# A change to a kernel

A Trainium2 kernel in Tile. Each change is traced through the code before it is run; then its result is given, and at the end why.

## The inputs

From the reference program:

~~~python
D_MODEL = 1024
BATCH = 1
SEQ = 512
DEPTH = 1
DEC_BATCH = 1
DEC_SEQ = 64
PAST_LEN = 512
CHUNK = 64
N_HEADS = 16
KV_HEADS = 4
HEAD_DIM = 64
GROUP = N_HEADS // KV_HEADS
WINDOW = 128
N_WIN_CHUNKS = WINDOW // CHUNK
BAND = WINDOW + CHUNK
CONV_W = 31
D_CONV = D_MODEL
D_FF = ((8 * D_MODEL // 3 + 255) // 256) * 256
NUM_BUCKETS = 32
MAX_DISTANCE = 128
EPS = 1e-6
NEG = -1e30
Q_W = N_HEADS * HEAD_DIM
KV_W = KV_HEADS * HEAD_DIM
IN_W = Q_W + 2 * KV_W + 2 * D_CONV + 2 * D_MODEL
kernel_name = "chunk_causal_hybrid_swa_conformer_step"
_drawn_inputs = setup_inputs
def setup_inputs(seed: int = 0) -> dict:
    key = jax.random.key(seed)
    ks = jax.random.split(key, 32)
    f32 = jnp.float32
    nrm = lambda k, s, sc: jax.random.normal(k, s, f32) * sc
    return {
        "x_prompt": nrm(ks[0], (BATCH, SEQ, D_MODEL), 1.0),
        "x_sample": nrm(ks[1], (DEC_BATCH, DEC_SEQ, D_MODEL), 1.0),
        "cache_k": nrm(ks[2], (DEPTH, DEC_BATCH, WINDOW, KV_HEADS, HEAD_DIM), 1.0),
        "cache_v": nrm(ks[3], (DEPTH, DEC_BATCH, WINDOW, KV_HEADS, HEAD_DIM), 1.0),
        "cache_conv": nrm(ks[4], (DEPTH, DEC_BATCH, CONV_W - 1, D_CONV), 0.5),
        "c_prompt": nrm(ks[5], (BATCH, D_MODEL), 1.0),
        "c_sample": nrm(ks[6], (DEC_BATCH, D_MODEL), 1.0),
        "rel_table": nrm(ks[7], (NUM_BUCKETS, N_HEADS), 0.5),
        "w_ada": nrm(ks[8], (DEPTH, D_MODEL, 6 * D_MODEL), 0.5 * D_MODEL ** -0.5),
        "b_ada": nrm(ks[9], (DEPTH, 6 * D_MODEL), 0.01),
        "norm1_g": 1.0 + nrm(ks[10], (DEPTH, D_MODEL), 0.02),
        "norm2_g": 1.0 + nrm(ks[11], (DEPTH, D_MODEL), 0.02),
        "w_in": nrm(ks[12], (DEPTH, D_MODEL, IN_W), D_MODEL ** -0.5),
        "sink": nrm(ks[13], (DEPTH, N_HEADS), 0.5),
        "w_attn_out": nrm(ks[14], (DEPTH, Q_W, D_MODEL), Q_W ** -0.5),
        "dw_w": nrm(ks[15], (DEPTH, CONV_W, D_CONV), CONV_W ** -0.5),
        "dw_b": nrm(ks[16], (DEPTH, D_CONV), 0.01),
        "conv_ln_g": 1.0 + nrm(ks[17], (DEPTH, D_CONV), 0.02),
        "conv_ln_b": nrm(ks[18], (DEPTH, D_CONV), 0.01),
        "w_conv_out": nrm(ks[19], (DEPTH, D_CONV, D_MODEL), D_CONV ** -0.5),
        "w_out": nrm(ks[20], (DEPTH, D_MODEL, D_MODEL), D_MODEL ** -0.5),
        "w_ffn_up": nrm(ks[21], (DEPTH, D_MODEL, 2 * D_FF), D_MODEL ** -0.5),
        "w_ffn_down": nrm(ks[22], (DEPTH, D_FF, D_MODEL), D_FF ** -0.5),
        "final_g": 1.0 + nrm(ks[23], (D_MODEL,), 0.02),
    }
def setup_inputs(seed=0):
    import zlib
    import numpy as np
    out = dict(_drawn_inputs(seed))
    spreads = {}
    factors = {'rel_table': 5.102,
     'b_ada': 3.868,
     'norm1_g': 2.773,
     'norm2_g': 8.0,
     'sink': 64.0,
     'dw_b': 8.0,
     'conv_ln_g': 23.231,
     'conv_ln_b': 46.683,
     'final_g': 8.078}
    for name, (base, spread) in spreads.items():
        noise = np.random.default_rng([zlib.crc32(name.encode()), seed]).standard_normal(out[name].shape)
        drawn = base * np.exp(spread * noise) if base else spread * noise
        out[name] = __import__('jax').numpy.asarray(drawn.astype(out[name].dtype))
    for name, factor in factors.items():
        out[name] = (out[name] * factor).astype(out[name].dtype)
    return out
~~~

## The kernel

This version passes the check below. Parts that the changes do not touch are left out, as marked.

~~~python
import math
from contextlib import ExitStack
import numpy as np
import concourse.bass as bass
import concourse.tile as tile
from concourse import mybir
from concourse._compat import with_exitstack
from concourse.masks import make_identity
F32 = mybir.dt.float32
BF16 = mybir.dt.bfloat16
F32R = mybir.dt.float32r
AF = mybir.ActivationFunctionType
ALU = mybir.AluOpType
PSUM = bass.MemoryType.PSUM
DRAM = bass.MemoryType.DRAM
P = 128
D = 1024
KT = D // P
NS = 64
NP = 512
NT = NS + NP
CA = 320
CB = NT - CA
HALF = ((0, CA), (CA, NT))
SEG = (((0, NS, 1), (NS, CA, 0)), ((CA, NT, 0),))
HB = NT // 2
HALF2 = ((0, HB), (HB, NT))
SEG2 = (((0, NS, 1), (NS, HB, 0)), ((HB, NT, 0),))
NCH = NT // 64
DFF = 2816
FT = DFF // P
CW = 31
HIST = CW - 1
ZW = HIST + NS + HIST + NP
YW = NT + HIST
EPS = 1e-6
WINDOW = 128
BAND = WINDOW + 64
NB_KEYS = WINDOW + NT
NBLK = NB_KEYS // 64
V_N1, V_N2, V_NF, V_LG, V_LB, V_DB, V_BA, V_DW, V_SK, V_CT = 0, 8, 16, 24, 32, 40, 48, 96, 344, 352
V_W = 368
SH1, SC1, GT1, SH2, SC2, GT2 = 0, 8, 16, 24, 32, 40
N_EARLY = 4
SIDE = 5
LOADS = (0, -1, 1, 2, 3, -2, 4, 5, 6, 7)
ROW_SH = (0, 6)
ROW_AT = 4
COL_SH = tuple(k for k in range(KT) if k not in ROW_SH)
ENG = mybir.EngineType
TAPS = (2, 1, 1)
EARLY, LESS = 8, 2
FCH = ((0, 8), (8, 16), (16, 22))
N_PRE = 8
S_ORDER = (1, 6, 2, 5, 7, 3, 4)
LO_V = ((6, 7), (6, 5, 7, 3))
H2_FROM = 3
ROWS, ROWS_AT = 6, 3
N_GLU = [("g", i) if s == 0 else ("a", i) for i in range(8) for s in range(2)]
N_P0 = [("v", 0), ("k", 0)] + [("q", i) for i in range(4)]
N_P1 = [("v", 1), ("k", 1)] + [("q", 4 + i) for i in range(4)]
N_GA = [("ga", i) for i in range(8)]
N_GB = [("gb", i) for i in range(8)]
N_IN = N_GLU + N_P0 + N_P1 + N_GB[:N_EARLY] + N_GA + N_GB[N_EARLY:]
@with_exitstack
def layer_kernel(ctx: ExitStack, tc: tile.TileContext, a):
    nc = tc.nc
    cp = ctx.enter_context(tc.tile_pool(name="cp", bufs=1))
    ps = ctx.enter_context(tc.tile_pool(name="ps", bufs=1, space=PSUM))
    dr = ctx.enter_context(tc.tile_pool(name="dr", bufs=1, space=DRAM))
    def sb(shape, tag, dt=F32, bufs=1):
        return cp.tile(shape, dt, tag=tag, name=tag, bufs=bufs)
    def bank(tag):
        return ps.tile([P, 512], F32, tag=tag, name=tag)
    def bank2(tag):
        return ps.tile([P, 2, 512], F32, tag=tag, name=tag)
    vec = sb([P, V_W], "vec")
    nc.sync.dma_start(out=vec, in_=a["vec"])
    one = sb([P, P], "one")
    nc.vector.memset(one, 1.0)
    crow = []
    for g in range(2):
        t = sb([P, D], f"kv{2 + g}")
        (nc.vector if g else nc.gpsimd).memset(t, 0.0)
        nc.sync.dma_start(out=t[0:1], in_=a["crow"][:, D * g : D * g + D])
        crow.append(t)
    ident = sb([P, P], "ident")
    make_identity(nc, ident)
    ones = sb([P, P], "ones")
    nc.vector.memset(ones, 1.0 / D)
    one1 = sb([1, P], "one1")
    nc.vector.memset(one1, 1.0)
# ... lines 93 to 97 left out
    nc.vector.memset(epsc, EPS)
    def rstd_rows(out, sqs, n, mk, whole=True):
        c = {CA: 80, CB: 128, HB: 96}[n]
        m = n // c
        st = out[:c, 504 : 504 + m]
        rs = sb([P, 4], "rs", bufs=2)[:c, :m]
        dgs = []
        def zero():
            nc.tensor.matmul(st, lhsT=one1[:, :c], rhs=zc[0:1].to_broadcast([1, m]), start=True, stop=False)
        def add(sq, last):
            for j in range(m):
                nc.tensor.matmul(
                    st[:, j : j + 1], lhsT=sq[:, j * c : j * c + c], rhs=ones[:, 0:1], start=False, stop=last and j == m - 1
                )
        def root():
            nc.scalar.activation(out=rs, in_=st, func=AF.Sqrt, bias=epsc[:c])
            nc.vector.reciprocal(out=rs, in_=rs)
            dg = mk()[:c, :n].rearrange("p (j x) -> p j x", x=c)
            dgs.append(dg)
            for j in range(m):
                if j % 2:
                    nc.scalar.activation(out=dg[:, j], in_=ident[:c, :c], func=AF.Copy, scale=rs[:, j : j + 1])
                else:
                    nc.vector.tensor_scalar(out=dg[:, j], in0=ident[:c, :c], scalar1=rs[:, j : j + 1], scalar2=None, op0=ALU.mult)
        def spread():
            for j in range(m):
                nc.tensor.matmul(out[:, j * c : j * c + c], lhsT=one[:c], rhs=dgs[0][:, j], start=True, stop=True)
            return out[:, :n]
        zero()
        if not whole:
            return add, root, spread
        for i, sq in enumerate(sqs):
            add(sq, i == len(sqs) - 1)
        root()
        return spread()
    def to_psum(cbs, g, tag):
        t = bank2(tag).rearrange("p a b -> p (a b)")
        nc.scalar.copy(out=t, in_=cbs[g])
        cbs[g] = t
    def shift_split(x, o, hi, lo, f, h):
        for s0, s1, g in SEG[h]:
            xs = x[:, s0 - o : s1 - o]
            nc.scalar.activation(out=hi[:, s0:s1], in_=xs, func=AF.Identity, bias=ada[:, f, g : g + 1])
            nc.vector.scalar_tensor_tensor(
                out=lo[:, s0:s1], in0=xs, scalar=ada[:, f, g : g + 1], in1=hi[:, s0:s1].bitcast(F32),
                op0=ALU.add, op1=ALU.subtract,
            )
    def vcol(o, i):
        return vec[:, o + i : o + i + 1]
    ada = sb([P, 48, 2], "ada")
    sc_a = sb([P, 2, KT, 2], "sc_a")
    chunks = []
    for j in range(len(N_IN)):
        chunks.append((("in", j), a["w_in"][j], KT))
    chunks += [(("ao", n), a["w_ao"][n], KT) for n in range(8)]
    chunks += [(("co", n), a["w_co"][n], KT) for n in range(8)]
    chunks += [(("wo", n), a["w_o"][n], KT) for n in range(8)]
    units = []
    for i, (key, _, nk) in enumerate(chunks):
        for k0 in range(0, nk, 4):
            units.append((i, key, k0, min(4, nk - k0), None))
    def add_chunk(key, src, nk, split=True):
        chunks.append((key, src, nk))
        if split:
            for k0 in range(0, nk, 4):
                units.append((len(chunks) - 1, key, k0, min(4, nk - k0), None))
    oldest = {}
    def add_pair(i):
        for x, kind in enumerate("gu"):
            add_chunk(("f" + kind, i), a["w_up"][2 * i + x], KT, False)
        c = len(chunks) - 1
        for m in S_ORDER:
            if i < N_PRE and m < 3:
                continue
            oldest[len(units)] = c if m == 4 else c - 1
            units.append((c, ("st", i, m), 0, 4, (c, m)))
    pre0 = len(chunks)
    for i in range(N_PRE):
        add_chunk(("pre", i), a["w_up"][2 * i], KT, False)
    first_two = [x for i in range(N_PRE + 1) for x in ((i, 1), (i - 1, 2)) if 0 <= x[0] < N_PRE]
    for i, m in first_two:
        oldest[len(units)] = pre0 + max(0, i - (m == 1))
        units.append((pre0 + i, ("st", i, m), 0, 4, (pre0 + i + 1, m)))
    for c, (f0, f1) in enumerate(FCH):
        for i in range(f0, f1):
            add_pair(i)
        for h in range(2 if c == len(FCH) - 1 else 1):
            for n in range(8):
                add_chunk(("fd", n, c, h), a["w_dn"][n][:, f0:f1], f1 - f0)
    units[: 2 * SIDE] = units[0 : 2 * SIDE : 2] + units[1 : 2 * SIDE : 2]
    last_unit = {u[1]: j for j, u in enumerate(units)}
    raws, split = {}, {}
    state = {"raw": 0, "unit": 0}
    RAW, SPL = 4, 4
    hold = {}
    def load_raw():
        i = state["raw"]
        key, src, nk = chunks[i]
        t = sb([P, KT, P], "wraw", bufs=RAW)
        nc.sync.dma_start(out=t[:, :nk], in_=src)
        raws[i] = t
        state["raw"] = i + 1
    sums = {}
    def pair_source(c, m):
        if m in (1, 2):
            return raws[c - 1][:, 4 * m - 4 : 4 * m]
        if m == 4:
            return raws[c][:, 4:8]
        g0, g1, u0, u1 = (raws[c - 1 + x // 2][:, 4 * (x % 2) : 4 * (x % 2) + 4] for x in range(4))
        def total(op, x, y):
            t = pair_sum()
            op(out=t, in0=x, in1=y)
            return t
        if m == 6:
            sums[c, 5] = total(nc.vector.tensor_add, u0, u1)
            sums[c, 6] = total(nc.vector.tensor_sub, sums[c, 5], g0)
        elif m == 7:
            sums[c, 7] = total(nc.vector.tensor_sub, g0, u0)
        elif m == 3:
            sums[c, 3] = total(nc.vector.tensor_sub, g1, sums[c, 6])
        return sums[c, m]
    n_sum = [0]
    def pair_sum():
        n_sum[0] += 1
        return ft([P, 4, P], f"wx{n_sum[0] % 4}")
    def split_unit():
        i, key, k0, n, pair = units[state["unit"]]
        while state["raw"] <= i:
            load_raw()
        src = pair_source(*pair) if pair else raws[i][:, k0 : k0 + n]
        where = hold.get((key, k0))
        if where is None:
            hi = sb([P, 4, P], "whi", F32R, bufs=SPL)[:, :n]
            lo = sb([P, 4, P], "wlo", F32R, bufs=SPL)[:, :n]
        else:
            hi, lo = where()
        nc.scalar.copy(out=hi, in_=src)
        last = key[0] == "fd" and key[2] == len(FCH) - 1
        eng = nc.vector if last or (pair and pair[1] in LO_V[key[1] >= FCH[0][1]]) else nc.gpsimd
        eng.tensor_sub(out=lo, in0=src, in1=hi.bitcast(F32))
        split[key, k0] = (hi, lo)
        state["unit"] += 1
    def weights(key, ahead=2):
        while state["unit"] <= min(len(units) - 1, last_unit[key] + ahead):
            split_unit()
        most = units[last_unit[key]][0] + 1 + RAW
        if state["unit"] < len(units):
            most = min(most, oldest.get(state["unit"], units[state["unit"]][0]) + RAW)
        while state["raw"] < min(len(chunks), most):
            load_raw()
        def w(k, whole=False):
            hi, lo = split[key, k // 4 * 4]
            return hi.rearrange("p k n -> p (k n)") if whole else (hi[:, k % 4], lo[:, k % 4])
        return w
    def mm3(out, w, k, xh, xl, first, last, again=False):
        hi, lo = w(k)
        nc.tensor.matmul(out, lhsT=hi, rhs=xh, start=first, stop=False, skip_group_check=again)
        nc.tensor.matmul(out, lhsT=hi, rhs=xl, start=False, stop=False, skip_group_check=again)
        nc.tensor.matmul(out, lhsT=lo, rhs=xh, start=False, stop=last, skip_group_check=again)
    mmtags = {"l": ["m0", "m1"], "i": 0}
    def mmbank():
        l = mmtags["l"]
        mmtags["i"] += 1
        return bank(l[mmtags["i"] % len(l)])
    def gemm(key, xs, halves=(0, 1)):
        out = []
        for h in halves:
            w = weights(key, 1 + h)
            b = mmbank()
            n = HALF[h][1] - HALF[h][0]
            for k in range(KT):
                xh, xl = xs(k, h)
                mm3(b[:, :n], w, k, xh, xl, k == 0, k == KT - 1)
            out.append(b[:, :n])
        return out
    with tc.tile_pool(name="sp", bufs=1) as sp:
        def st(shape, tag, dt=F32, bufs=1):
            return sp.tile(shape, dt, tag=tag, name=tag, bufs=bufs)
        wat = {}
        def load_wat(k):
            if k % 4 < 2:
                q = sb([P, 2, D], f"qa{2 + k % 4}")
                t = [q[:, 0], q[:, 1].rearrange("p (i n) -> p i n", n=P)]
            else:
# ... lines 282 to 289 left out
        def load_first(k0):
            for i in range(SIDE):
                nc.sync.dma_start(out=raws[i][:, k0 : k0 + 4], in_=a["w_in"][i][:, k0 : k0 + 4])
        def in_pair(tags):
            return tuple(sb([P, 4, P], t, F32R) for t in tags)
        def in_kv(j):
            t = sb([P, 2, 4, P], f"kv{j}", F32R)
            return t[:, 0], t[:, 1]
        for i in range(SIDE):
            raws[i] = sb([P, KT, P], "wraw", bufs=RAW) if i < 3 else st([P, KT, P], f"wraw{i}")
            if i < 4:
                hold[chunks[i][0], 4] = lambda i=i: in_kv(4 + i)
            else:
                hold[chunks[i][0], 0] = lambda: in_pair(("z4", "z5"))
                hold[chunks[i][0], 4] = lambda: in_pair(("z6", "z7"))
        state["raw"] = SIDE
        xt = []
        for q in range(2):
            t = sb([P, 4, NT], f"qa{q}")
            for j in range(4):
                nc.sync.dma_start(out=t[:, j], in_=a["xT"][:, 4 * q + j])
# ... lines 311 to 316 left out
        FULL = ((0, NS, 1), (NS, NT, 0))
        cdram = dr.tile([2, D], F32, tag="cdram", name="cdram")
# ... lines 319 to 328 left out
        def ada_cols(out, wt, cbt, dumps, gs=(0, 1)):
            for g in gs:
                nc.vector.scalar_tensor_tensor(
                    out=dumps[g], in0=wt, scalar=1.0, in1=cbt[g], op0=ALU.mult, op1=ALU.mult,
                    accum_out=out[:, g : g + 1],
                )
        def scales(which, src, bias, norm, k0, k1):
            for k in range(k0, k1):
                nc.vector.scalar_tensor_tensor(
                    out=sc_a[:, which, k], in0=src[:, k], scalar=bias[:, k : k + 1],
                    in1=vcol(norm, k).to_broadcast([P, 2]), op0=ALU.add, op1=ALU.mult,
                )
        def ada_col(k):
            if k in ROW_SH:
                return
            for i in range(KT):
                nc.tensor.matmul(
                    cols[:, 2 * k : 2 * k + 2], lhsT=wat[k][1][:, i], rhs=ct[:, i], start=i == 0, stop=i == KT - 1
                )
        def make_t(k):
            for s0, s1, g in FULL:
                nc.vector.scalar_tensor_tensor(
                    out=xt[k][:, s0:s1], in0=xt[k][:, s0:s1], scalar=sc_a[:, 0, k, g : g + 1],
                    in1=rstd[:, s0:s1], op0=ALU.mult, op1=ALU.mult,
                )
        def shift(k):
            f = SH1 + k
            src = cols[:, 2 * k : 2 * k + 2]
            if k in ROW_SH:
                src = ada[:, f]
                if k == 0:
                    ada_cols(src, wat[k][1], cbs, dumps)
            if k == 0:
                nc.vector.tensor_scalar_add(out=ada[:, f], in0=src, scalar1=vcol(V_BA, f))
            else:
                nc.scalar.activation(out=ada[:, f], in_=src, func=AF.Identity, bias=vcol(V_BA, f))
        def scale(k):
            if k == 0:
                nc.vector.tensor_scalar(
                    out=sc_a[:, 0, k], in0=sc1[:, k], scalar1=vcol(V_N1, k), scalar2=bsn[:, k : k + 1],
                    op0=ALU.mult, op1=ALU.add,
                )
                return
            nc.scalar.activation(
                out=sc_a[:, 0, k], in_=sc1[:, k], func=AF.Identity, scale=vcol(V_N1, k), bias=bsn[:, k : k + 1]
            )
        def row(k, g):
            if k < KT:
                ada_cols(sc1[:, k], wat[k][0], cbs, dumps, (g,))
# ... lines 378 to 394 left out
        def kpass(k, i):
            first, last = k == 0 and i == 0, k == KT - 1 and i == 2
            for h, (c0, c1) in enumerate(HALF):
                for t in range(SIDE):
                    if accs[t][h] is None:
                        continue
                    w = split[chunks[t][0], k // 4 * 4][1 if i == 1 else 0][:, k % 4]
                    x = hl[k] if i == 2 else hh[k]
                    nc.tensor.matmul(
                        accs[t][h], lhsT=w, rhs=x[:, c0:c1], start=first and h == 0, stop=last and (h == 0 or t % 2 == 1)
                    )
        with tc.manual_schedule(engines={ENG.PE, ENG.DVE, ENG.Activation, ENG.Pool}):
# ... lines 407 to 411 left out
            def broadcast(g):
                t = bank2("cva" if g else "sa")
                for j in range(2):
                    nc.tensor.matmul(
                        t[:, j], lhsT=one, rhs=crow[g][:, 512 * j : 512 * j + 512], start=True, stop=True
                    )
                nc.scalar.activation(out=cb[:, g], in_=t.rearrange("p a b -> p (a b)"), func=AF.Silu)
# ... lines 419 to 439 left out
            def keep_up(n):
                for _ in range(n):
                    nc.tensor.matmul(idle, lhsT=zr.to_broadcast([P, P]), rhs=zr.to_broadcast([P, 512]), start=True, stop=True)
            keep_up(6)
            parts_ = [rstd_rows(outs[h], None, c1 - c0, lambda h=h: sb([P, CA], f"gbr{1 - h}" if h else "lsum"), False) for h, (c0, c1) in enumerate(HALF)]
# ... lines 445 to 481 left out
    def hx(k, h):
        c0, c1 = HALF[h]
        return hh[k][:, c0:c1], hl[k][:, c0:c1]
# ... lines 485 to 492 left out
    ap_ = mid.enter_context(tc.tile_pool(name="ap", bufs=1))
    def at(shape, tag, dt=F32, bufs=1):
        return ap_.tile(shape, dt, tag=tag, name=tag, bufs=bufs)
    Z_P = 2 * HIST + NS
    sgs = {}
    def evac_g(h, b):
        c0, c1 = HALF[h]
        if h == 0:
            sgs[0] = at([P, NT], "sv")
        nc.scalar.activation(out=sgs[0][:, c0:c1], in_=b, func=AF.Sigmoid)
    def evac_a(i, h, b):
        z, s = zt[i], sgs[0]
        if h == 0:
            nc.vector.tensor_mul(out=z[:, HIST : HIST + NS], in0=b[:, :NS], in1=s[:, :NS])
            nc.vector.tensor_mul(out=z[:, Z_P : Z_P + CA - NS], in0=b[:, NS:CA], in1=s[:, NS:CA])
            nc.gpsimd.tensor_copy(out=ncv[:, i, 1], in_=z[:, NS : NS + HIST])
        else:
            nc.vector.tensor_mul(out=z[:, Z_P + CA - NS : ZW], in0=b, in1=s[:, CA:NT])
            nc.gpsimd.tensor_copy(out=ncv[:, i, 0], in_=z[:, ZW - HIST : ZW])
            if i:
                pending.append(i)
    pending, active = [], []
    cvtags = {"l": ["cva", "sa"]}
    def run_bg(n, first=None):
        for x in range(n):
            while pending and len(active) < len(cvtags["l"]):
# ... lines 519 to 534 left out
    def conv_done(i, acc):
        nc.scalar.copy(out=zt[i][:, 0:NS], in_=acc[:, 0:NS])
        nc.scalar.copy(out=zt[i][:, NS:NT], in_=acc[:, NS + HIST : YW])
        done.append(i)
        if len(done) == 2:
            ln["sum"] = sb([P, NT], "lsum")
            nc.gpsimd.tensor_add(out=ln["sum"], in0=zt[done[0]][:, :NT], in1=zt[i][:, :NT])
        elif len(done) > 2:
            nc.gpsimd.tensor_add(out=ln["sum"], in0=ln["sum"], in1=zt[i][:, :NT])
    ln = {}
    def conv_tap(i, j, tag):
        if j == 0:
            cvt[i] = bank2(tag)
        acc = cvt[i].rearrange("p a b -> p (a b)")[:, :YW]
        src = zt[i][:, j : j + YW]
        w = vcol(V_DW, i * CW + j)
        if j == 0:
            nc.vector.tensor_scalar(out=acc, in0=src, scalar1=w, scalar2=vcol(V_DB, i), op0=ALU.mult, op1=ALU.add)
        else:
            nc.vector.scalar_tensor_tensor(out=acc, in0=src, scalar=w, in1=acc, op0=ALU.mult, op1=ALU.add)
        if j == CW - 1:
            conv_done(i, acc)
    pbg = []
    def run_pbg(n):
        for _ in range(min(n, len(pbg))):
            pbg.pop(0)()
    def pool_tap(i, j):
        src = zt[i][:, j : j + YW]
        w = vcol(V_DW, i * CW + j)
        if j == 0:
            cvt[i] = sb([P, YW], "gbr0")
            nc.scalar.activation(out=cvt[i], in_=src, func=AF.Identity, scale=w, bias=vcol(V_DB, i))
            return
        t = at([P, YW], ("ph", "pl")[j % 2])
        nc.scalar.activation(out=t, in_=src, func=AF.Copy, scale=w)
        nc.gpsimd.tensor_add(out=cvt[i], in0=cvt[i], in1=t)
        if j == CW - 1:
            conv_done(i, cvt[i])
# ... lines 573 to 580 left out
    rbd = dr.tile([16, 64 * 255], F32, tag="rbd", name="rbd")
# ... lines 582 to 594 left out
    def proj(kind, i, halves=(0, 1)):
        for h in halves:
            products(kind, i, h)()
# ... lines 598 to 626 left out
    def gbs(i):
        return 4 + (i // 2 + 2) % 4
# ... lines 629 to 644 left out
    def load_bias(p):
        out = []
        for u in range(2):
            t = at([P, 2, BAND], f"bias{u}", bufs=2)
            for i in range(2):
                for s in range(2):
                    hd = (2 * p + s) * 4 + 2 * u + i
                    src = rbd[hd, 63 : 63 + 254 * 64].rearrange("(q r) -> q r", r=254)[:, :BAND]
                    nc.sync.dma_start(out=t[64 * i : 64 * i + 64, s], in_=src)
            out.append(t)
        return out
# ... lines 656 to 668 left out
    def put_k(p, src, c0):
        n = src.shape[-1]
        for s in range(2):
            r = slice(64 * s, 64 * s + 64)
            dst = kh[p][r, s, c0 : c0 + n]
            nc.scalar.copy(out=dst, in_=src[r])
            nc.vector.tensor_sub(out=kl[p][r, s, c0 : c0 + n], in0=src[r], in1=dst.bitcast(F32))
    def put_v(p, src, b0, n, compact=False):
        for s in range(2):
            r = slice(64 * s, 64 * s + 64)
            x = src[r] if compact else src[r, :, 64 * s : 64 * s + 64]
            dst = vh[p][r, b0 : b0 + n, 64 * s : 64 * s + 64]
            nc.scalar.copy(out=dst, in_=x)
            nc.vector.tensor_sub(out=vl[p][r, b0 : b0 + n, 64 * s : 64 * s + 64], in0=x, in1=dst.bitcast(F32))
    def evac_kv_out(t, p, h, b):
        if h == 0:
            nc.scalar.copy(out=t[:, p, 0:64], in_=b[:, 0:64])
        else:
            nc.scalar.copy(out=t[:, p, 64:192], in_=b[:, CB - 128 : CB])
    def evac_k(p, h, b):
        put_k(p, b, WINDOW + HALF[h][0])
        evac_kv_out(ko, p, h, b)
    vds = {}
    def evac_v(p, h, b):
# ... lines 693 to 695 left out
        c0, c1 = HALF[h][0] // 64, HALF[h][1] // 64
# ... lines 697 to 701 left out
        for c in range(c0, c1, 4):
            late.append(lambda wait=False, c=c, n=min(4, c1 - c): turn_v(p, vd, c, n, wait))
    late = []
    def turn_v(p, vd, c, n, wait):
        t = bank("s3")
        for x in range(n):
            nc.tensor.transpose(t[:, x * P : (x + 1) * P], vd[:, c + x].rearrange("p a b -> p (a b)"), ident)
        put = lambda: put_v(p, t[:, : n * P].rearrange("p (c x) -> p c x", x=P), 2 + c, n)
        return put if wait else put()
    def evac_q(j, h, b):
        p, i = j // 4, j % 4
        c0, c1 = HALF[h]
        src = b.rearrange("p (c t) -> p c t", t=64)
        dh = qh[p][:, c0 // 64 : c1 // 64, i]
        nc.scalar.activation(out=dh, in_=src, func=AF.Copy, scale=-0.125)
        nc.vector.scalar_tensor_tensor(
            out=ql[p][:, c0 // 64 : c1 // 64, i], in0=src, scalar=-0.125, in1=dh.bitcast(F32),
            op0=ALU.mult, op1=ALU.subtract,
        )
    def chunk_range(ch):
        b0 = 0 if ch == 0 else max(3, ch)
        j0 = 0 if ch <= 0 else max(0, 3 - ch)
        return b0, j0
    biases, sps, probs, pts = {}, {}, {}, {}
    def scores(p, ch, u):
        b0, j0 = chunk_range(ch)
# ... lines 728 to 752 left out
    def normalise(p, ch, u):
        _, j0 = chunk_range(ch)
        e, den = probs[u]
        pn = at([P, 3, 2, 64], "pn", bufs=2)
        nc.vector.reciprocal(out=den, in_=den)
        for x in range(2):
            nc.gpsimd.tensor_scalar(
                out=pn[:, j0:3, x], in0=e[:, x, j0 * 64 : BAND].rearrange("p (j t) -> p j t", t=64),
                scalar1=den[:, x : x + 1], scalar2=0.0, op0=ALU.mult, op1=ALU.add,
            )
        probs[u] = pn
    def transposes(p, ch, u):
        _, j0 = chunk_range(ch)
        if u == 0:
            pts[0] = bank2("sa").rearrange("p a b -> p (a b)")[:, : 3 * 256].rearrange("p (j u x) -> p j u x", u=2, x=P)
        for j in range(j0, 3):
            nc.tensor.transpose(pts[0][:, j, u], probs[u][:, j].rearrange("p a b -> p (a b)"), ident)
    def parts(ch):
        _, j0 = chunk_range(ch)
        pt = pts[0]
        ph = at([P, 3, 2, P], "ph", F32R)
        pl = at([P, 3, 2, P], "pl", F32R)
        nc.scalar.copy(out=ph[:, j0:3], in_=pt[:, j0:3])
        nc.vector.tensor_sub(out=pl[:, j0:3], in0=pt[:, j0:3], in1=ph[:, j0:3].bitcast(F32))
        return ph, pl
    def values(p, ch, ph, pl):
        b0, j0 = chunk_range(ch)
# ... lines 780 to 787 left out
        src = o.rearrange("p (i t) -> p i t", t=64)
        nc.scalar.copy(out=qh[p][:, ch], in_=src)
# ... lines 790 to 813 left out
    with tc.manual_schedule(engines={ENG.PE, ENG.DVE, ENG.Activation, ENG.Pool}):
# ... lines 815 to 845 left out
        for i in range(8):
            g = sigs[i // 2][:, i % 2]
            nc.scalar.activation(out=g, in_=g, func=AF.Sigmoid)
    nc.sync.dma_start(out=a["o_k"], in_=ko)
    nc.sync.dma_start(out=a["o_v"], in_=vo)
    nc.sync.dma_start(out=a["o_conv"], in_=ncv)
    run_pbg(len(pbg))
    mid.close()
    with tc.tile_pool(name="lp", bufs=1) as lp:
        def lt(shape, tag, dt=F32, bufs=1):
            return lp.tile(shape, dt, tag=tag, name=tag, bufs=bufs)
# ... lines 857 to 861 left out
        ada_todo = []
        for j, f in enumerate([GT1 + k for k in range(8)] + [SH2 + k for k in range(8)] + [SC2 + k for k in range(8)]):
            ada_todo.append((KT + len(ROW_SH) + j, f))
        def ada_bg(wait=None):
            j, f = ada_todo.pop(0)
            t = lt([P, D], "wat2", bufs=2)
            if wait is not None:
                nc.vector.tensor_copy(out=t[:, 0:1], in_=wait[:, 0:1])
            nc.sync.dma_start(out=t, in_=a["w_ada_n"][j])
            ada_cols(ada[:, f], t, cbs, [dump2, dump2])
            nc.vector.tensor_scalar_add(out=ada[:, f], in0=ada[:, f], scalar1=vcol(V_BA, f))
        mmtags["l"] = ["m0", "m1", "s2", "s3"]
        def ln_mean():
            mu = bank2("sa")
            for h, (c0, c1) in enumerate(HALF):
                nc.tensor.matmul(mu[:, h, : c1 - c0], lhsT=ones, rhs=ln["sum"][:, c0:c1], start=True, stop=True)
            ln["mu"] = mu
        def ln_center(i):
            for h, (c0, c1) in enumerate(HALF):
                nc.vector.tensor_sub(out=zt[i][:, c0:c1], in0=zt[i][:, c0:c1], in1=ln["mu"][:, h, : c1 - c0])
            tag = {0: "lsum", 4: "gbr1", 5: "gbr2", 7: "gbr0"}.get(i)
            q = sb([P, NT], tag) if tag else lt([P, NT], "ltmp", bufs=2)
            nc.scalar.activation(out=q, in_=zt[i][:, :NT], func=AF.Square)
            if i in (0, 4):
                ln.setdefault("sq", []).append(q)
            else:
                (nc.gpsimd if i > 4 else nc.vector).tensor_add(out=ln["sq"][-1], in0=ln["sq"][-1], in1=q)
            if i == 7:
                nc.gpsimd.tensor_add(out=ln["sq"][0], in0=ln["sq"][0], in1=ln["sq"].pop())
        def ln_rstd():
            var = bank2("cva")
            ln["r"] = [
                rstd_rows(var[:, h], [t[:, c0:c1] for t in ln["sq"]], c1 - c0, lambda: lt([P, NT], "ltmp", bufs=2))
                for h, (c0, c1) in enumerate(HALF)
            ]
        ch_, cl_ = [None] * 8, [None] * 8
        def ln_out(i):
            ch_[i], cl_[i] = sb([P, NT], f"h{i}", F32R), sb([P, NT], f"h{8 + i}", F32R)
            z = zt[i][:, :NT]
            for h, (c0, c1) in enumerate(HALF):
                nc.vector.tensor_mul(out=z[:, c0:c1], in0=z[:, c0:c1], in1=ln["r"][h])
            g = lt([P, NT], "ltmp", bufs=2)
            nc.scalar.activation(out=g, in_=z, func=AF.Sigmoid, scale=vcol(V_LG, i), bias=vcol(V_LB, i))
            nc.vector.tensor_scalar(out=z, in0=z, scalar1=vcol(V_LG, i), scalar2=vcol(V_LB, i), op0=ALU.mult, op1=ALU.add)
            nc.vector.tensor_mul(out=g, in0=g, in1=z)
            nc.scalar.copy(out=ch_[i], in_=g)
            nc.vector.tensor_sub(out=cl_[i], in0=g, in1=ch_[i].bitcast(F32))
        def att(k, h):
            p, i = k // 4, k % 4
            c0, c1 = HALF[h]
            return qh[p][:, c0 // 64 : c1 // 64, i], ql[p][:, c0 // 64 : c1 // 64, i]
# ... lines 913 to 919 left out
        ln_rstd()
        to_psum(cbs, 0, "sa")
        for _ in range(ROWS):
            ada_bg()
        for n in range(8):
            b = gemm(("ao", n), att)
            g = sigs[n // 2][:, n % 2]
            for h, (c0, c1) in enumerate(HALF):
                nc.vector.tensor_mul(out=g[:, c0:c1], in0=b[h], in1=g[:, c0:c1])
            ln_out(n)
        for i in range(8):
            if len(ada_todo) > 16:
                ada_bg(zt[ROWS_AT] if i < 2 else None)
        def cx(k, h):
            c0, c1 = HALF[h]
            return ch_[k][:, c0:c1], cl_[k][:, c0:c1]
        mq = [sb([P, 4, NT], f"qa{i}", F32R) for i in range(4)]
        mh = [mq[k // 4][:, k % 4] for k in range(8)]
        ml = [mq[2 + k // 4][:, k % 4] for k in range(8)]
        def in_kv(j, part):
            if part == 0:
                kvw[j] = [sb([P, 2, 4, P], f"kv{2 * j + x}", F32R) for x in range(2)]
            return kvw[j][0][:, part], kvw[j][1][:, part]
        kvw = {}
        for j in range(4):
            for part in range(2):
                hold[("wo", 2 + j), 4 * part] = lambda j=j, part=part: in_kv(j, part)
        to_psum(cbs, 1, "cva")
        for n in range(8):
            b = gemm(("co", n), cx)
            ya = sigs[n // 2][:, n % 2]
            g = sigs[gbs(n)][:, n % 2]
            for h, (c0, c1) in enumerate(HALF):
                nc.vector.tensor_mul(out=g[:, c0:c1], in0=b[h], in1=g[:, c0:c1])
                m = lt([P, CA], "ltmp", bufs=2)
                nc.vector.tensor_add(out=m[:, : c1 - c0], in0=ya[:, c0:c1], in1=g[:, c0:c1])
                nc.scalar.copy(out=mh[n][:, c0:c1], in_=m[:, : c1 - c0])
                nc.vector.tensor_sub(out=ml[n][:, c0:c1], in0=m[:, : c1 - c0], in1=mh[n][:, c0:c1].bitcast(F32))
            for _ in range(2):
                if ada_todo:
                    ada_bg()
        scales(1, ada[:, SC2 : SC2 + 8], one[:, 0:8], V_N2, 0, 8)
    fp = ctx.enter_context(tc.tile_pool(name="fp", bufs=1))
    def ft(shape, tag, dt=F32, bufs=1):
        if tag.startswith("gbr"):
            return sb(shape, tag, dt)
        return fp.tile(shape, dt, tag=tag, name=tag, bufs=bufs)
    def tt():
        return ft([P, HB], "t", bufs=12)
    xtags = ["wx0", "wx1", "wx2", "wx3", "gbr0", "gbr1", "gbr2", "f21"]
    for j in range(2):
        for part in range(2):
            tg = xtags[4 * j + 2 * part : 4 * j + 2 * part + 2]
            hold[("wo", 6 + j), 4 * part] = lambda tg=tg: tuple(ft([P, 4, P], t, F32R) for t in tg)
    x1 = []
    for k in range(8):
        t = sb([P, NT], f"z{k}")
        nc.sync.dma_start(out=t, in_=a["xT"][:, k])
        x1.append(t)
    def mx(k, h):
        c0, c1 = HALF2[h]
        return mh[k][:, c0:c1], ml[k][:, c0:c1]
    def residual(n, h, b, kind, ssq=None):
        c0, c1 = HALF2[h]
        for s0, s1, g in SEG2[h]:
            nc.vector.scalar_tensor_tensor(
                out=x1[n][:, s0:s1], in0=b[:, s0 - c0 : s1 - c0], scalar=ada[:, kind + n, g : g + 1],
                in1=x1[n][:, s0:s1], op0=ALU.mult, op1=ALU.add,
            )
        if ssq is None:
            return
        q = sb([P, CA], ("ko", "vo")[h])[:, :HB] if n == 0 else tt()
        nc.scalar.activation(out=q, in_=x1[n][:, c0:c1], func=AF.Square)
        if n % 7 == 0:
            ssq.append(q)
        else:
            nc.gpsimd.tensor_add(out=ssq[0], in0=ssq[0], in1=q)
    def half_rstd(h, ssq, tag):
        return rstd_rows(bank(tag), ssq, HB, lambda: sb([P, CA], "lsum"))
    def product(out, w, xs, n, first=True):
        for k in range(n):
            mm3(out, w, k, *xs(k), first and k == 0, k == n - 1, not first)
    half = lambda t: (t[:, :HB], t[:, HB:])
    parts_of = {}
    for j in range(4):
        for m, i in ((1, j), (2, 4 + j), (6, 8 + j), (5, 12 + j)):
            parts_of[m, j] = half(sb([P, NT], f"h{i}", F32R))
    for x, m in enumerate((7, 3, 4)):
        for j in range(4):
            if j % 2 == 0:
                kvt = sb([P, 4, HB], f"kv{2 * x + j // 2}", F32R)
            parts_of[m, j] = (kvt[:, 2 * (j % 2)], kvt[:, 2 * (j % 2) + 1])
    n_part = [0]
    def make_parts(m, j, src):
        hi, lo = parts_of[m, j]
        nc.scalar.copy(out=hi, in_=src)
        (nc.gpsimd if m in (7, 4) else nc.vector).tensor_sub(out=lo, in0=src, in1=hi.bitcast(F32))
    def make_h2(k, h, r, x):
        c0, c1 = HALF2[h]
        for s0, s1, g in SEG2[h]:
            nc.vector.scalar_tensor_tensor(
                out=x[:, s0 - c0 : s1 - c0], in0=x1[k][:, s0:s1], scalar=sc_a[:, 1, k, g : g + 1],
                in1=r[:, s0 - c0 : s1 - c0], op0=ALU.mult, op1=ALU.mult,
            )
        for s0, s1, g in SEG2[h]:
            xs = x[:, s0 - c0 : s1 - c0]
            nc.scalar.activation(out=xs, in_=xs, func=AF.Identity, bias=ada[:, SH2 + k, g : g + 1])
    def wo(n, h):
        w = weights(("wo", n), 1 + h)
        b = mmbank()[:, :HB]
        product(b, w, lambda k: mx(k, h), KT)
        return b
    mmtags["l"] = ["m0", "m1", "s2", "s3"]
    r2, ssqs = [None, None], [[], []]
    b0 = ft([P, 8, HB], "b0")
    for n in range(8):
        residual(n, 0, wo(n, 0), GT1, ssqs[0])
    for n in range(8):
        residual(n, 1, wo(n, 1), GT1, ssqs[1])
        if n == H2_FROM - 1:
            r2[0] = half_rstd(0, ssqs[0], "cva")
        if n >= H2_FROM:
            k = n - H2_FROM
            make_h2(k, 0, r2[0], b0[:, k])
            make_parts(1 + k // 4, k % 4, b0[:, k])
    r2[1] = half_rstd(1, ssqs[1], "sa")
    for k in range(8 - H2_FROM, 8):
        make_h2(k, 0, r2[0], b0[:, k])
        make_parts(1 + k // 4, k % 4, b0[:, k])
    def st_product(out, i, m, first, ahead=2):
        product(out, weights(("st", i, m), ahead), lambda j: parts_of[m, j], 4, first)
    early = {}
    ones_ = [sb([P, 4, HB], f"kv{6 + x}") for x in range(2)]
    for i, m in first_two:
        if m == 1:
            early[i] = [bank(("m0", "m1", "s2", "s3")[i % 4])[:, :HB], ones_[i // 4][:, i % 4]]
        bk, t = early[i]
        st_product(bk, i, m, m == 1)
        if m == 1:
            nc.scalar.copy(out=t, in_=bk)
        else:
            early[i] = t, tt()
            nc.scalar.activation(out=early[i][1], in_=bk, func=AF.Silu)
    b1 = [sb([P, 8, HB], f"qa{x}") for x in (1, 3)]
    h01, h11 = (lambda j: b1[0][:, j]), (lambda j: b1[1][:, j])
    t1, t2 = (lambda j: b1[0][:, 4 + j]), (lambda j: b1[1][:, 4 + j])
    for j in range(4):
        make_h2(j, 1, r2[1], h01(j))
        make_h2(4 + j, 1, r2[1], h11(j))
        nc.vector.tensor_sub(out=t1(j), in0=h01(j), in1=b0[:, j])
        nc.vector.tensor_sub(out=t2(j), in0=h11(j), in1=t1(j))
        make_parts(6, j, t2(j))
    for j in range(4):
        make_parts(5, j, t1(j))
    for j in range(4):
        nc.vector.tensor_sub(out=h01(j), in0=h11(j), in1=h01(j))
        make_parts(7, j, h01(j))
    for j in range(4):
        make_parts(3, j, h11(j))
    for j in range(4):
        nc.vector.tensor_sub(out=t2(j), in0=b0[:, 4 + j], in1=t2(j))
        make_parts(4, j, t2(j))
    cb3 = {}
    def gate_start():
        for g in range(2):
            cb3[g] = sb([P, KT, P], "wraw", bufs=RAW).rearrange("p k n -> p (k n)")
            nc.sync.dma_start(out=cb3[g], in_=cdram[g].partition_broadcast(P))
            to_psum(cb3, g, ("cva", "sa")[g])
    dump3 = sb([P, D], "lsum", BF16)
    def gate_row(k):
        t = sb([P, KT, P], "wraw", bufs=RAW).rearrange("p k n -> p (k n)")
        nc.sync.dma_start(out=t, in_=a["w_ada_n"][KT + len(ROW_SH) + 24 + k])
        ada_cols(ada[:, GT2 + k], t, cb3, [dump3, dump3])
        nc.vector.tensor_scalar_add(out=ada[:, GT2 + k], in0=ada[:, GT2 + k], scalar1=vcol(V_BA, GT2 + k))
    acts = {}
    def up(i):
        c1, c6, c5, c7 = (bank(t)[:, :HB] for t in ("m0", "m1", "s2", "s3"))
        def six():
            st_product(c6, i, 6, True)
        if i < N_PRE:
            u, sil = early[i]
            six()
        else:
            u, sil = tt(), tt()
            st_product(c1, i, 1, True)
            nc.scalar.copy(out=u, in_=c1)
            six()
            st_product(c1, i, 2, False)
            nc.scalar.activation(out=sil, in_=c1, func=AF.Silu)
        x = i % 8
        if x % 4 == 0:
            fq[:] = [sb([P, 4, NT], f"qa{x // 4 + 2 * y}", F32R) for y in range(2)]
        acts[i] = hi, lo = fq[0][:, x % 4], fq[1][:, x % 4]
        def act(t, bk, s):
            s0, s1 = HALF2[t]
            nc.vector.tensor_mul(out=bk, in0=bk, in1=s)
            nc.scalar.copy(out=hi[:, s0:s1], in_=bk)
            nc.vector.tensor_sub(out=lo[:, s0:s1], in0=bk, in1=hi[:, s0:s1].bitcast(F32))
        nc.vector.tensor_add(out=u, in0=c6, in1=u)
        st_product(c5, i, 5, True)
        v = tt()
        nc.vector.tensor_add(out=v, in0=c5, in1=u)
        st_product(c7, i, 7, True)
        nc.vector.tensor_add(out=v, in0=c7, in1=v)
        st_product(c5, i, 3, False)
        nc.vector.tensor_add(out=c5, in0=c5, in1=u)
        nc.scalar.activation(out=c5, in_=c5, func=AF.Silu)
        st_product(c7, i, 4, False)
        act(1, c5, v)
        nc.vector.tensor_add(out=c7, in0=c7, in1=u)
        act(0, c7, sil)
    fq = [None, None]
    n_dn = [0]
    def down(out, n, c, h, k0=0, k1=None, wh=0):
        f0, f1 = FCH[c]
        k1 = f1 - f0 if k1 is None else k1
        w = weights(("fd", n, c, wh), 2)
        s0, s1 = HALF2[h]
        for k in range(k0, k1):
            hi, lo = acts[f0 + k]
            mm3(out, w, k, hi[:, s0:s1], lo[:, s0:s1], k == 0, k == f1 - f0 - 1)
    for c in range(len(FCH) - 1):
        for i in range(*FCH[c]):
            up(i)
        mmtags["i"] = 3
        if c == 0:
            yt = [ft([P, 8, HB], "b0"), *(sb([P, 4, HB], f"kv{6 + x}") for x in range(2))]
            ysum = [[yt[0][:, n] for n in range(8)], [yt[1 + n // 4][:, n % 4] for n in range(8)]]
            gate_start()
        for n in range(8):
            for h in range(2):
                b = mmbank()[:, :HB]
                down(b, n, c, h)
                if c == 0:
                    nc.scalar.copy(out=ysum[h][n], in_=b)
                else:
                    nc.vector.tensor_add(out=ysum[h][n], in0=b, in1=ysum[h][n])
                    residual(n, h, ysum[h][n], GT2)
            if c == 0:
                gate_row(n)
    c = len(FCH) - 1
    for i in range(*FCH[c]):
        up(i)
    mmtags["i"] = 3
    ssqs = [[], []]
    for n in range(8):
        b = mmbank()[:, :HB]
        down(b, n, c, 0)
        residual(n, 0, b, GT2, ssqs[0])
    rst = [rstd_rows(bank(("cva", "sa")[h]), None, HB, lambda: tt(), False) for h in range(2)]
    def stats(h, i):
        rst[h][0](ssqs[h][i], i == 1)
    for n in range(7):
        b = mmbank()[:, :HB]
        down(b, n, c, 1, wh=1)
        residual(n, 1, b, GT2, ssqs[1])
        if n == 0:
            stats(0, 0)
            stats(0, 1)
            rst[0][1]()
        if n == 1:
            r = rst[0][2]()
            for k in range(8):
                nc.vector.scalar_tensor_tensor(
                    out=x1[k][:, :HB], in0=x1[k][:, :HB], scalar=vcol(V_NF, k), in1=r, op0=ALU.mult, op1=ALU.mult,
                )
                nc.sync.dma_start(out=a["o_y"][:, k, :HB], in_=x1[k][:, :HB])
    b = mmbank()[:, :HB]
    weights(("fd", 7, c, 1))
    with tc.manual_schedule(engines={ENG.PE, ENG.DVE, ENG.Activation, ENG.Pool}):
        nc.scalar.activation(out=sb([P, 4], "rs", bufs=2)[:, 0:1], in_=ssqs[1][0][:, 0:1], func=AF.Sqrt)
        for k in range(5, 7):
            nc.scalar.activation(out=x1[k][:, HB:], in_=x1[k][:, HB:], func=AF.Copy, scale=vcol(V_NF, k))
        down(b, 7, c, 1, wh=1)
        stats(1, 0)
        residual(7, 1, b, GT2, ssqs[1])
        stats(1, 1)
        rst[1][1]()
        r = rst[1][2]()
        y = sb([P, 8, HB], "qa1")
        for k in (0, 1, 2, 3, 4, 7):
            nc.vector.scalar_tensor_tensor(
                out=y[:, k], in0=x1[k][:, HB:], scalar=vcol(V_NF, k), in1=r, op0=ALU.mult, op1=ALU.mult,
            )
            if k == 0:
                rc = tt()
                nc.scalar.copy(out=rc, in_=r)
                for j in range(5, 7):
                    nc.gpsimd.tensor_mul(out=y[:, j], in0=x1[j][:, HB:], in1=rc)
            for k0, k1 in {0: [(0, 1)], 2: [(1, 3), (5, 7)], 4: [(3, 5)], 7: [(7, 8)]}.get(k, []):
                nc.sync.dma_start(out=a["o_y"][:, k0:k1, HB:], in_=y[:, k0:k1])
def rel_buckets():
    rel = np.arange(256, dtype=np.int64) - (WINDOW + 63)
    nb, max_exact = 16, 8
    n = np.abs(rel)
    nf = np.maximum(n, 1).astype(np.float32)
    large = max_exact + (
        np.log(nf / np.float32(max_exact)) / np.float32(math.log(128 / max_exact)) * np.float32(nb - max_exact)
    ).astype(np.int32)
    large = np.minimum(large, nb - 1)
    return np.where(rel > 0, nb, 0) + np.where(n < max_exact, n, large)
def kernel(**inputs):
# ... lines 1222 to 1226 left out
    def tiles(w):
        k, n = w.shape
        return cont(w.reshape(k // P, P, n // P, P).transpose(2, 1, 0, 3))
    def cols(v):
        return v.reshape(-1, P).T
# ... lines 1232 to 1245 left out
    fts = [SC1 + k for k in range(KT)] + [SH1 + k for k in ROW_SH]
    fts += [f + k for f in (GT1, SH2, SC2, GT2) for k in range(8)]
    w_ada_n = cont(np.stack([w_ada[:, P * f : P * f + P].T for f in fts]))
    c = cat([x["c_prompt"], x["c_sample"]], axis=0)
# ... lines 1250 to 1269 left out
    ckv_tail = cat([ck[64:].reshape(64, 256), cv[64:].reshape(64, 256)], axis=1)
    onehot = (rel_buckets()[None, :] == np.arange(32)[:, None]).astype(np.float32)
    arrays = {
        "vec": vec, "crow": c.reshape(1, 2 * D), "xT": xT, "w_ada_k": w_ada_k, "w_ada_n": w_ada_n,
# ... lines 1274 to 1282 left out
    }
    nc = bacc.Bacc("TRN2", target_bir_lowering=False, num_devices=1, dynamic_dma_scratch_size=2048)
    aps = {}
    for k, v in arrays.items():
        aps[k] = nc.dram_tensor(k, v.shape, mybir.dt.from_np(v.dtype), kind="ExternalInput").ap()
    for k, s in outs.items():
        aps[k] = nc.dram_tensor(k, s, F32, kind="ExternalOutput").ap()
    with tile.TileContext(nc, schedule_with_timeline_sim=True) as tc:
        layer_kernel(tc, aps)
    r = run_bass_kernel_spmd(nc, [arrays], core_ids=[0]).results[0]
# ... lines 1293 to 1295 left out
    def kv(o, old):
        t = np.asarray(o).transpose(2, 1, 0).reshape(192, 4, 64)
        new_s = cat([old.reshape(64, 4, 64), t[:64]], axis=0)
        return cont(t[64:])[None, None], new_s[None, None]
    kp, ks = kv(r["o_k"], tail[:, :256])
    vp, vs = kv(r["o_v"], tail[:, 256:])
    return (
        cont(y[NS:])[None], cont(y[:NS])[None], kp, vp, cont(conv[0])[None, None],
        ks, vs, cont(conv[1])[None, None],
    )
~~~

## The check

Each version is built for the chip and then run in the instruction-level simulator with its race detector on. The run must end, and the outputs must be finite and agree with the reference within bounds. A version can fail by a data race, a semaphore race, a deadlock, NaN or inf, wrong values, a read of memory that it has not written, or a refusal by the build. The simulator fills memory that was never written with NaN and refuses most reads of bytes that still belong to an earlier tile. Tile gives a tile its slot at its first write; tiles of one tag take their slots in the order in which the code first writes them, while other ready work may be reordered; a deadlock over slots is found when the kernel is built.

## Change 1, to the kernel above

~~~diff
--- before.py
+++ after.py
@@ -53,7 +53,7 @@
 FCH = ((0, 8), (8, 16), (16, 22))
 N_PRE = 8
 S_ORDER = (1, 6, 2, 5, 7, 3, 4)
-LO_V = ((6, 7), (6, 5, 7, 3))
+LO_V = ((6, 7), (6, 5, 7))
 H2_FROM = 3
 ROWS, ROWS_AT = 6, 3
 N_GLU = [("g", i) if s == 0 else ("a", i) for i in range(8) for s in range(2)]
@@ -204,15 +204,15 @@
         if m == 4:
             return raws[c][:, 4:8]
         g0, g1, u0, u1 = (raws[c - 1 + x // 2][:, 4 * (x % 2) : 4 * (x % 2) + 4] for x in range(4))
-        def total(op, x, y):
-            t = pair_sum()
+        def total(op, x, y, tag=None):
+            t = bank(tag).rearrange("p (k n) -> p k n", n=P) if tag else pair_sum()
             op(out=t, in0=x, in1=y)
             return t
         if m == 6:
             sums[c, 5] = total(nc.vector.tensor_add, u0, u1)
-            sums[c, 6] = total(nc.vector.tensor_sub, sums[c, 5], g0)
+            sums[c, 6] = total(nc.vector.tensor_sub, sums[c, 5], g0, "cva")
         elif m == 7:
-            sums[c, 7] = total(nc.vector.tensor_sub, g0, u0)
+            sums[c, 7] = total(nc.vector.tensor_sub, g0, u0, "sa")
         elif m == 3:
             sums[c, 3] = total(nc.vector.tensor_sub, g1, sums[c, 6])
         return sums[c, m]
@@ -1009,18 +1009,26 @@
             if j % 2 == 0:
                 kvt = sb([P, 4, HB], f"kv{2 * x + j // 2}", F32R)
             parts_of[m, j] = (kvt[:, 2 * (j % 2)], kvt[:, 2 * (j % 2) + 1])
-    n_part = [0]
-    def make_parts(m, j, src):
+    def make_parts(m, j, src, shift=None):
         hi, lo = parts_of[m, j]
-        nc.scalar.copy(out=hi, in_=src)
-        (nc.gpsimd if m in (7, 4) else nc.vector).tensor_sub(out=lo, in0=src, in1=hi.bitcast(F32))
-    def make_h2(k, h, r, x):
+        if shift is None:
+            nc.scalar.copy(out=hi, in_=src)
+            nc.vector.tensor_sub(out=lo, in0=src, in1=hi.bitcast(F32))
+            return
+        nc.scalar.activation(out=hi, in_=src, func=AF.Identity, bias=shift)
+        nc.vector.scalar_tensor_tensor(
+            out=lo, in0=src, scalar=shift, in1=hi.bitcast(F32), op0=ALU.add, op1=ALU.subtract
+        )
+    def scale_h2(k, h, r, x):
         c0, c1 = HALF2[h]
         for s0, s1, g in SEG2[h]:
             nc.vector.scalar_tensor_tensor(
                 out=x[:, s0 - c0 : s1 - c0], in0=x1[k][:, s0:s1], scalar=sc_a[:, 1, k, g : g + 1],
                 in1=r[:, s0 - c0 : s1 - c0], op0=ALU.mult, op1=ALU.mult,
             )
+    def make_h2(k, h, r, x):
+        c0, c1 = HALF2[h]
+        scale_h2(k, h, r, x)
         for s0, s1, g in SEG2[h]:
             xs = x[:, s0 - c0 : s1 - c0]
             nc.scalar.activation(out=xs, in_=xs, func=AF.Identity, bias=ada[:, SH2 + k, g : g + 1])
@@ -1042,7 +1050,6 @@
             k = n - H2_FROM
             make_h2(k, 0, r2[0], b0[:, k])
             make_parts(1 + k // 4, k % 4, b0[:, k])
-    r2[1] = half_rstd(1, ssqs[1], "sa")
     for k in range(8 - H2_FROM, 8):
         make_h2(k, 0, r2[0], b0[:, k])
         make_parts(1 + k // 4, k % 4, b0[:, k])
@@ -1050,35 +1057,51 @@
         product(out, weights(("st", i, m), ahead), lambda j: parts_of[m, j], 4, first)
     early = {}
     ones_ = [sb([P, 4, HB], f"kv{6 + x}") for x in range(2)]
-    for i, m in first_two:
-        if m == 1:
-            early[i] = [bank(("m0", "m1", "s2", "s3")[i % 4])[:, :HB], ones_[i // 4][:, i % 4]]
-        bk, t = early[i]
-        st_product(bk, i, m, m == 1)
-        if m == 1:
-            nc.scalar.copy(out=t, in_=bk)
-        else:
-            early[i] = t, tt()
-            nc.scalar.activation(out=early[i][1], in_=bk, func=AF.Silu)
-    b1 = [sb([P, 8, HB], f"qa{x}") for x in (1, 3)]
-    h01, h11 = (lambda j: b1[0][:, j]), (lambda j: b1[1][:, j])
-    t1, t2 = (lambda j: b1[0][:, 4 + j]), (lambda j: b1[1][:, 4 + j])
-    for j in range(4):
-        make_h2(j, 1, r2[1], h01(j))
-        make_h2(4 + j, 1, r2[1], h11(j))
-        nc.vector.tensor_sub(out=t1(j), in0=h01(j), in1=b0[:, j])
-        nc.vector.tensor_sub(out=t2(j), in0=h11(j), in1=t1(j))
-        make_parts(6, j, t2(j))
-    for j in range(4):
-        make_parts(5, j, t1(j))
-    for j in range(4):
-        nc.vector.tensor_sub(out=h01(j), in0=h11(j), in1=h01(j))
-        make_parts(7, j, h01(j))
-    for j in range(4):
-        make_parts(3, j, h11(j))
-    for j in range(4):
-        nc.vector.tensor_sub(out=t2(j), in0=b0[:, 4 + j], in1=t2(j))
-        make_parts(4, j, t2(j))
+    def early_products(todo):
+        for i, m in todo:
+            if m == 1:
+                early[i] = [bank(("m0", "m1", "s2", "s3")[i % 4])[:, :HB], ones_[i // 4][:, i % 4]]
+            bk, t = early[i]
+            st_product(bk, i, m, m == 1)
+            if m == 1:
+                nc.scalar.copy(out=t, in_=bk)
+            else:
+                early[i] = t, tt()
+                nc.scalar.activation(out=early[i][1], in_=bk, func=AF.Silu)
+    x01, x11 = (sb([P, 4, HB], f"qa{x}") for x in (1, 3))
+    sh2 = lambda k: ada[:, SH2 + k, 0:1]
+    dsh = sb([P, 4], "rs", bufs=2)
+    nc.vector.tensor_sub(out=dsh, in0=ada[:, SH2 + 4 : SH2 + 8, 0], in1=ada[:, SH2 : SH2 + 4, 0])
+    if True:
+        add, root, spread = rstd_rows(bank("sa"), None, HB, lambda: sb([P, CA], "lsum"), False)
+        early_products(first_two[:1])
+        for x, sq in enumerate(ssqs[1]):
+            add(sq, x == len(ssqs[1]) - 1)
+        root()
+        early_products(first_two[1:2])
+        r = spread()
+        for j in range(4):
+            scale_h2(j, 1, r, x01[:, j])
+            scale_h2(4 + j, 1, r, x11[:, j])
+        for j in range(4):
+            tj = bank2(("cva", "sa")[j % 2])
+            t1, t2 = tj[:, 0, :HB], tj[:, 1, :HB]
+            nc.vector.scalar_tensor_tensor(
+                out=t1, in0=x01[:, j], scalar=sh2(j), in1=b0[:, j], op0=ALU.add, op1=ALU.subtract
+            )
+            nc.vector.scalar_tensor_tensor(
+                out=t2, in0=x11[:, j], scalar=sh2(4 + j), in1=t1, op0=ALU.add, op1=ALU.subtract
+            )
+            make_parts(6, j, t2)
+            make_parts(5, j, t1)
+            nc.vector.tensor_sub(out=t2, in0=b0[:, 4 + j], in1=t2)
+            nc.vector.scalar_tensor_tensor(
+                out=t1, in0=x11[:, j], scalar=dsh[:, j : j + 1], in1=x01[:, j], op0=ALU.add, op1=ALU.subtract
+            )
+            make_parts(7, j, t1)
+            make_parts(3, j, x11[:, j], sh2(4 + j))
+            make_parts(4, j, t2)
+        early_products(first_two[2:])
     cb3 = {}
     def gate_start():
         for g in range(2):
~~~

### Trace

1. Hunks in order.
- `LO_V`: for i >= 8 the low part of m=3 moves from DVE to Pool.
- `total`: sums 6 and 7 move from `wx` SBUF tags to PSUM tags "cva" and "sa". Sums 5 and 3 stay in `wx`.
- `make_parts` gains `shift`, and all low parts run on DVE. `scale_h2` is split out of `make_h2`.
- `half_rstd(1, …)` goes. The second half's norm is opened as `add`, `root`, `spread` on bank "sa", between early products on m0..s3.
- `x01`, `x11` (qa1, qa3) hold unshifted rows. `dsh` takes an "rs" slot. t1 and t2 live in `bank2` of "cva"/"sa".

2. Engines of the new PSUM sums. Does Pool meet a PSUM operand? The Trainium skill (PSUM) states that GpSimd cannot access PSUM. For m=6 and m=7 both rows of `LO_V` contain 6 and 7, so the low part is on `nc.vector` and the high part on `nc.scalar`. For m=3, `nc.vector.tensor_sub, g1, sums[c, 6]` has one PSUM input and writes a `wx` tile; Pool then reads only SBUF. Closed. Shape: 512 fp32 viewed as [P,4,128], one bank; "cva" and "sa" already have two-bank slots, so no space grows.

3. `make_parts` and the t1/t2 block. For j=0, t1 reads x01 and b0 (SBUF), t2 reads x11 (SBUF) and t1 (PSUM): one PSUM tensor each. `tensor_sub(out=t2, in0=b0[:, 4 + j], in1=t2)` likewise. Low parts read PSUM src with SBUF `hi`. Legal, all on ScalarE or DVE.

4. Values. Half 1 is `((HB, NT, 0),)`, so group 0's shift is the only one needed. t1 = h01 - b0; t2 = h11 - t1; m=7 is x11 + (sh[4+j] - sh[j]) - x01 = h11 - h01; m=3 is x11 + shift; m=4 is b0[4+j] - t2, after `make_parts(6, j, t2)` has read the old t2. These match the old formulas.

5. Norm and tags. `zero()` runs in `rstd_rows` with start=True on "sa"; the adds follow with start=False; the early product between them is in m0, so it clears another bank's bits. "rs": r2[0]'s tile, then `dsh`, then root's tile, which takes the slot of the first. `dsh` keeps the other through the j loop. r stays in "sa" until the last `scale_h2`, which precedes the j=1 tile of "sa" in the code. Each of these holds.

6. Lifetimes of "cva" and "sa" in the ordinary pairs. Pair i writes sum 6 at m=6 and last reads it at m=3. Sum 7 is written and read at m=7. The next pair's m=6 comes after m=3 in `units`, so one slot serves. Pair 0's m=6 is first split at the tail of `early_products(first_two[2:])`, after the last `tj`. No trouble there.

7. The other users: `gate_start()` calls `to_psum(cb3, g, ("cva", "sa")[g])` after `up(7)`. cb3[0] then holds "cva" and cb3[1] holds "sa" until the last `ada_cols(..., cb3, ...)` in `gate_row(7)`. Does any sum 6 get its first write before `gate_row(7)`? Let X be the chunk of ("fd", 7, 0, 0); fg8 = X+1, fu8 = X+2, fg9 = X+3, fu9 = X+4. In `down(b, 7, 0, 0)`, `weights(key, 2)` splits up to `last_unit[key] + 2`. Pair 8 is not below `N_PRE`, so its units are 1, 6, 2, 5, 7, 3, 4; the two split ahead are m=1 and m=6. So `sums[c, 6]` asks for "cva" in the code before `gate_row(7)` runs.

8. That alone need not block: other ready work may be reordered, and gate_row(7)'s DVE work could go ahead of the sum. What does gate_row(7) need? A tile of "wraw", of which there are RAW = 4.

9. Count of "wraw". At weights(fd 6): units are split through fd 7, the next unit is pair 8's m=1 with `oldest` X+1; `most` = min((X-1)+1+4, X+1+4) = X+4, so X+1, X+2, X+3 are loaded. Chunk X itself is read out by then. gate_row(6)'s tile follows as the fourth. At weights(fd 7): m=1 and m=6 are split, the next unit is m=2 with `oldest` c-1 = X+1; `most` = min(X+5, X+5), so X+4 is loaded and takes the place of gate_row(6)'s tile. Then gate_row(7) asks for a tile, after X+1..X+4 in the tag's order.

10. Who frees one of those four?
- X+1: read by `sums[c, 5], g0` at m=6, whose output needs "cva", and by `g0, u0` at m=7, whose output needs "sa".
- X+2: read by the same m=7 sum for u0, and by m=4.
- X+3 and X+4: pair 9's gate and up weights, read by pair 9's own sums 6 and 7, which come later in the same two tags.

So none can be released until a sum gets "cva" or "sa". "cva" is held by cb3[0] and "sa" by cb3[1], both until gate_row(7) has read them.

11. The ring: gate_row(7)'s DMA waits for a "wraw" slot; that slot waits for pair 8's sums; the first of these waits for "cva"; "cva" waits for gate_row(7). Reordering does not open it, since each link is a slot and not a place on a queue. Before the change, sums 6 and 7 went to `wx` tiles, so X+1 could be released without `cb3`; the last gate row merely came late. Now that exit is gone.

12. Remaining places. At the end, `rst` takes "cva" and "sa" after `up(21)`, with no later pair. For c=1, no gate row runs, so the sums of pair 16 meet no cb3. Nothing further.

13. Weighing: operands, values and the norm all hold. The cycle of step 11 is fixed by slot counts and the code's order of first writes, so it is met on every schedule, and slot cycles are found at build. The forecast is a deadlock between "cva" and "wraw" around `gate_row(7)`.

Verdict before the run: it deadlocks (chance of passing: 4 in 100).

### Result

The version deadlocked.

~~~text
DeadlockException: Deadlock detected!
Tile sa_8550 (needed by I-8551, InstTensorTensor from kernel.py::209) is waiting for a slot of tag 'sa' (without tag= or offset=, a tile's tag is its name) of pool 'ps' (bufs=1); all of that tag's slots are held by sa_7969.
Tile cva_8447 (needed by I-8448, InstTensorTensor from kernel.py::209) is waiting for a slot of tag 'cva' (without tag= or offset=, a tile's tag is its name) of pool 'ps' (bufs=1); all of that tag's slots are held by cva_7965.
Tile wraw_8506 (needed by I-8507, InstDMACopy from kernel.py::1114) is waiting for a slot of tag 'wraw' (without tag= or offset=, a tile's tag is its name) of pool 'cp' (bufs=4); all of that tag's slots are held by wraw_8248, wraw_8315, wraw_8382, wraw_8453.
If the tiles on a line above must be live at the same time, raise bufs= for their tag or give some of them another tag.
  line 1313, in kernel: with tile.TileContext(nc, schedule_with_timeline_sim=True) as tc:
~~~

## Trying a fix

Steps 7 to 11 found it. Line 1114 is the DMA of `gate_row(7)`; `cva_7965` and `sa_7969` hold `cb3`, and four `wraw` tiles wait behind the sums `cva_8447` and `sa_8550`. A repair must request the last gate row's tile before `weights` for ("fd", 7, 0, 0) loads X+4 and splits m=6.

~~~diff
--- before.py
+++ after.py
@@ -1171,4 +1171,6 @@
             gate_start()
         for n in range(8):
+            if c == 0:
+                gate_row(n)
             for h in range(2):
                 b = mmbank()[:, :HB]
@@ -1179,6 +1181,4 @@
                     nc.vector.tensor_add(out=ysum[h][n], in0=b, in1=ysum[h][n])
                     residual(n, h, ysum[h][n], GT2)
-            if c == 0:
-                gate_row(n)
     c = len(FCH) - 1
     for i in range(*FCH[c]):
~~~

At the moved `gate_row(7)`, only X+1, X+2 and X+3 hold `wraw` tiles for pairs 8 and 9; the fourth slot comes from `gate_row(6)`. All `cb3` reads then precede the first new "cva" request, and X+4 takes the last gate row's slot. `gate_row(0)` takes the slot freed by `to_psum` of `cb3[1]`. The dataflow is unchanged, PSUM does not grow, and every PSUM sum remains. A numerical or race fault hidden by the build failure is the remaining risk. Chance of passing: 88 in 100.

The patched version passed the check.

The build and run pass, so the moved call cures the fault and keeps every PSUM sum; it was not run on a chip. It gives up having X+4 requested ahead of the last gate row: that load now waits for `gate_row(7)`'s slot. "A repair must request" is too strong: putting the two sums back on their `wx` tags would also open the ring, though it would give up the PSUM sums. No other printed place needs mending.

## Why change 1 failed

The rule is from the message: a tag's waiting tile needs one of its holders released. Before the change the gate order was the same, but sums 6 and 7 went to `wx` tiles. The chunks that those sums read could therefore leave "wraw" while `cb3` still held "cva" and "sa", and the last gate row got its slot.

On a chip. The build stops while the instructions are being ordered, so no program exists and nothing reaches a chip.

The trace in hindsight. Steps 7 to 11 decided it. The recount of step 9 holds: X+1 to X+3 are loaded one each in the `weights` calls for fd 4, 5 and 6, X+4 in the call for fd 7, and the tile of `gate_row(7)` then needs a fifth slot.

The result settles the doubt of step 8: other ready work did not open the ring. Steps 2 to 6 on operands, values and the norm were not run in the failing version, since the build stopped first; the patched version ran those lines unchanged and passed.

To carry over. When a scratch tile moves to a tag that a long-lived tile also uses, list what that tile's last reader still has to allocate, and check that those slots can be freed without the moved scratch tile.
